# A change to a kernel

A Trainium2 kernel in raw Bass for eight cores. Each change is traced through the code before it is run; then its result is given, and at the end why.

## The inputs

From the reference program:

~~~python
D_MODEL = 2048
BATCH = 4
SEQ = 2048
DEPTH = 1
DEC_BATCH = 128
DEC_SEQ = 4
PAST_LEN = 16384
MIX_WIDTH = D_MODEL
C_CONV = MIX_WIDTH // 2
C_POOL = MIX_WIDTH - C_CONV
CONV_HEADS = 8
CONV_HEAD_DIM = C_CONV // CONV_HEADS
CONV_WIDTH = 31
POOL_WINDOWS = (2, 4, 8, 16)
N_POOL_GROUPS = len(POOL_WINDOWS)
POOL_GROUP = C_POOL // N_POOL_GROUPS
MAX_WINDOW = max(POOL_WINDOWS)
D_FF = 4 * D_MODEL
N_META = 16
EPS = 1e-6
def setup_inputs(seed: int = 0) -> dict:
    key = jax.random.key(seed)
    ks = jax.random.split(key, 20)
    f32 = jnp.float32
    n = lambda k, s, sc: jax.random.normal(k, s, f32) * sc
    return {
        "x_prompt": n(ks[0], (BATCH, SEQ, D_MODEL), 1.0),
        "x_sample": n(ks[1], (DEC_BATCH, DEC_SEQ, D_MODEL), 1.0),
        "state_conv": n(ks[2], (DEPTH, DEC_BATCH, CONV_WIDTH - 1, C_CONV), 0.5),
        "state_pool": n(ks[3], (DEPTH, DEC_BATCH, MAX_WINDOW - 1, C_POOL), 1.0),
        "meta_tokens": n(ks[4], (N_META, D_MODEL), 1.0),
        "norm_mix_g": 1.0 + n(ks[5], (DEPTH, D_MODEL), 0.02),
        "w_in": n(ks[6], (DEPTH, D_MODEL, 2 * C_CONV + C_POOL), D_MODEL ** -0.5),
        "w_dw": n(ks[7], (DEPTH, CONV_WIDTH, C_CONV), CONV_WIDTH ** -0.5),
        "b_dw": n(ks[8], (DEPTH, C_CONV), 0.02),
        "conv_ln_g": 1.0 + n(ks[9], (DEPTH, C_CONV), 0.02),
        "conv_ln_b": n(ks[10], (DEPTH, C_CONV), 0.02),
        "w_pool": n(ks[11], (DEPTH, N_POOL_GROUPS, POOL_GROUP, POOL_GROUP), POOL_GROUP ** -0.5),
        "pool_scale": 1.0 + n(ks[12], (DEPTH, C_POOL), 0.1),
        "w_out": n(ks[13], (DEPTH, C_CONV + C_POOL, D_MODEL), (C_CONV + C_POOL) ** -0.5),
        "norm_ffn_g": 1.0 + n(ks[14], (DEPTH, D_MODEL), 0.02),
        "w_up": n(ks[15], (DEPTH, D_MODEL, D_FF), D_MODEL ** -0.5),
        "w_down": n(ks[16], (DEPTH, D_FF, D_MODEL), D_FF ** -0.5),
        "final_norm_g": 1.0 + n(ks[17], (D_MODEL,), 0.02),
    }
~~~

## The kernel

This version passes the check below. Parts that the changes do not touch are left out, as marked.

~~~python
import contextlib
import numpy as np
import concourse.bass as bass
import concourse.mybir as mybir
from concourse.bass_utils import run_bass_kernel_spmd
F32 = mybir.dt.float32
BF16 = mybir.dt.bfloat16
AF = mybir.ActivationFunctionType
ALU = mybir.AluOpType
D = 2048
NPR = 1024
NH = 30
NS = 64
NSEQ = 16
PC = NH + NPR
NCOL = PC + NS
NTOK = NPR + NS
CC = 1024
DFF = 8192
EPS = 1e-6
WINDOWS = (2, 4, 8, 16)
UW = 1608
RW = 1600
XW = PC + NSEQ * 19
NR = 9
ARENA_BYTES = 212800
def bc(ap, dims):
    return bass.AP(ap.tensor, ap.offset, [list(ap.ap[0])] + [list(d) for d in dims])
TB = [(0, 512), (512, 512), (1024, 94)]
TBK = [(0, 512), (512, 512), (1024, 64)]
FIRST = [("g", 0), ("a", 0), ("g", 1), ("a", 1), ("g", 2)]
MAIN = [("x", 7), ("x", 6), ("cv", 0), ("g", 3), ("ln", 0), ("a", 3), ("cv", 1), ("x", 5), ("ln", 1), ("g", 4),
        ("cv", 2), ("a", 4), ("ln", 2), ("pm", 3), ("x", 4), ("cv", 3), ("g", 5), ("ln", 3), ("a", 5), ("cv", 4), ("pm", 2), ("g", 6),
        ("ln", 4), ("a", 6), ("cv", 5), ("x", 3), ("ln", 5), ("g", 7), ("cv", 6), ("a", 7), ("ln", 6), ("x", 2), ("x", 1),
        ("cv", 7), ("x", 0), ("pm", 1), ("ln", 7), ("pm", 0)]
CHUNKS = FIRST + [("a", 2)] + [it for it in MAIN if it[0] in "gax"]
MIXED = [("a", 2, 0), ("g", 0, 2), ("a", 2, 1), ("a", 0, 2), ("g", 1, 2), ("a", 1, 2), ("g", 2, 2), ("a", 2, 2)]
ROW = {"a": 0, "g": CC, "x": 2 * CC}
GATE_ORDER = [(j, tb) for tb in range(3) for j in range(3)] + [(j, tb) for j in range(3, 8) for tb in range(3)]
def build():
    nc = bass.Bass("TRN2", target_bir_lowering=False)
    dr = lambda n, s, k="ExternalInput": nc.dram_tensor(n, s, F32, kind=k).ap()
    xs0_d = dr("xs0", [8, 128, 1024])
    xs1_d = dr("xs1", [8, 128, 1024])
    xs2_d = dr("xs2", [128, 16 * 94])
    xr_d = dr("xr", [4, 128, 4 * NTOK])
    win_d = dr("w_in", [24, 128, D])
    wout_d = dr("w_out", [16, 128, D])
    wup_d = dr("w_up", [64, 128, D])
    wdn_d = dr("w_down", [64, 128, D])
    wpool_d = dr("w_pool", [128, 4 * 2 * 256])
    gv_d = dr("gv", [128, 48])
    prm_d = dr("prm", [128, 32])
    tap_d = dr("tap", [128, 8 * 4 * 8])
    i32_d = dr("i32", [128, 32])
    uch_d = dr("uch", [8, 128, NSEQ * 34])
    xph_d = dr("xph", [8, 128, NSEQ * 19])
    sc_d = dr("sc", [NSEQ, 30, CC])
    sp_d = dr("sp", [NSEQ, 15, CC])
    y_d = dr("y", [128, 16, NTOK], "ExternalOutput")
    uo_d = dr("uo", [128, 8 * 94], "ExternalOutput")
    xo_d = dr("xo", [128, 8 * 94], "ExternalOutput")
    nch_d = dr("nch", [NSEQ, 26, CC], "ExternalOutput")
    nph_d = dr("nph", [NSEQ, 11, CC], "ExternalOutput")
    with contextlib.ExitStack() as st:
        arena = st.enter_context(nc.sbuf_tensor("arena", [128, ARENA_BYTES // 4], F32))
        psum = st.enter_context(nc.psum_tensor("psum", [128, 8, 512], F32))
        sem = lambda n: st.enter_context(nc.semaphore(n))
        def view(off, dtype, nelem):
            nb = nelem * (4 if dtype == F32 else 2)
            assert off % 4 == 0 and nb % 4 == 0 and off + nb <= ARENA_BYTES, (off, nb)
            v = arena[:, off // 4:(off + nb) // 4]
            return v if dtype == F32 else v.bitcast(dtype)
        cur = [0]
        def alloc(nbytes):
            o = cur[0]
            cur[0] += (nbytes + 31) // 32 * 32
            return o
# ... lines 79 to 82 left out
        o_xfp = alloc(8 * 94 * 4)
        o_ring = alloc(NR * 4096)
        o_ht = alloc(16 * NCOL * 2)
        o_hc = alloc(16 * NTOK * 2)
        o_p = alloc(32768 + 3 * UW * 2)
        o_z = alloc(8 * NTOK * 4 + 3 * 2048 + NTOK * 4)
        assert cur[0] <= ARENA_BYTES, cur[0]
        o_u = o_p + 32768
        o_c32 = o_z + 4 * RW * 2 + 64
        o_v = o_c32 + 2 * NTOK * 4
        o_cb = o_v + NTOK * 4
        o_wt = o_cb + 2 * NTOK * 2
        o_sig = o_wt + 2 * 2048
        assert o_sig + 2 * NCOL * 4 <= o_z + 8 * NTOK * 4 + 3 * 2048 + NTOK * 4
        onesf = view(o_onesf, F32, 128)
        onesb = view(o_onesb, BF16, 128)
        GV = view(o_gv, F32, 48).rearrange("p (k c) -> p k c", k=3)
        PRM = view(o_prm, F32, 32).rearrange("p (j k) -> p j k", j=8)
        TAP = view(o_tap, F32, 256).rearrange("p (j k) -> p j k", j=8)
        I32 = view(o_i32, F32, 32)
        EPSC = view(o_eps, F32, 1)
        WP = view(o_wp, BF16, 2048).rearrange("p (g k d) -> p g k d", g=4, k=2)
        RSB = view(o_rs, F32, NCOL)
        UFP = view(o_ufp, F32, 752).rearrange("p (j t) -> p j t", j=8)
        XFP = view(o_xfp, F32, 752).rearrange("p (j t) -> p j t", j=8)
        RING = [view(o_ring + s * 4096, BF16, D) for s in range(NR)]
        W16 = [r.rearrange("p (c e) -> p c e", c=16) for r in RING]
        W8 = [r.rearrange("p (c e) -> p c e", c=8) for r in RING]
        HT = view(o_ht, BF16, 16 * NCOL).rearrange("p (c t) -> p c t", c=16)
        H2T = view(o_ht, BF16, 16 * NTOK).rearrange("p (c t) -> p c t", c=16)
        HC = view(o_hc, BF16, 16 * NTOK).rearrange("p (c t) -> p c t", c=16)
        AT = view(o_hc, BF16, 8 * NTOK).rearrange("p (c t) -> p c t", c=8)
# ... lines 115 to 117 left out
        SQA = [view(o_z + 6016 + s * 2048, F32, 512) for s in range(4)]
        SQ2 = view(o_z + 6016 + 8192, F32, 16 * 94)
        ACCA = view(o_z + 6016 + 8192 + 6016, F32, NCOL)
        XB = [view(o_p + s * XW * 4, F32, XW) for s in range(2)]
        SAB = [view(o_p + (2 + s) * XW * 4, F32, XW) for s in range(2)]
        PD = [view(o_p + 4 * XW * 4 + s * XW * 2, BF16, XW) for s in range(4)]
        U = [view(o_u + s * UW * 2, BF16, UW) for s in range(3)]
        R = [view(o_z + q * RW * 2, BF16, RW) for q in range(4)]
        C32 = [view(o_c32 + s * NTOK * 4, F32, NTOK) for s in range(2)]
        V = view(o_v, F32, NTOK)
        CB = view(o_cb, BF16, NTOK)
        CSQ = view(o_cb + NTOK * 2, BF16, NTOK)
        WT = [view(o_wt + s * 2048, BF16, 1024).rearrange("p (q k m) -> p q k m", q=4, k=8) for s in range(2)]
        SIG = [view(o_sig + s * NCOL * 4, F32, NCOL) for s in range(2)]
        X1 = [view(o_p + d * NTOK * 4, F32, NTOK) for d in range(8)] + [view(o_z + d * NTOK * 4, F32, NTOK) for d in range(8)]
        X1Q = [view(o_p, F32, 4 * NTOK), view(o_p + 16 * NTOK, F32, 4 * NTOK), view(o_z, F32, 4 * NTOK), view(o_z + 16 * NTOK, F32, 4 * NTOK)]
        RR = [view(o_z + 8 * NTOK * 4 + s * 2048, F32, 512) for s in range(3)]
        ACC = view(o_z + 8 * NTOK * 4 + 3 * 2048, F32, NTOK)
        def bank(b, n=512):
            return psum[:, b, 0:n]
        units, RANK = {}, {}
        reader_of, count = [], {"act": 0, "dve": 0}
        def unit(name, engine):
            units[name] = len(reader_of)
            count[engine] += 1
            reader_of.append((engine, count[engine]))
            RANK[name] = count[engine]
        for kind, j in FIRST[:2]:
            unit((kind, j, 0), "dve")
        unit(("ss", 0, 0), "act")
        for kind, j in FIRST[2:]:
            unit((kind, j, 0), "dve")
        for kind, j in FIRST:
# ... lines 151 to 155 left out
        for kind, j in MAIN:
            for tb in range(3):
                if kind in "gax":
                    unit((kind, j, tb), "dve")
                if kind == "cv":
                    unit((kind, j, tb), "act")
                if kind == "ln":
                    unit(("mu", j, tb), "dve")
                    unit(("e2", j, tb), "dve")
                if kind == "pm":
                    for oc in range(2):
                        unit((kind, j, oc, tb), "act")
        WO_ORDER = [(d, tb) for d in range(14) for tb in range(3)] + [(d, tb) for tb in range(3) for d in (14, 15)]
        DN_LAST = [(d, tb) for tb in range(3) for d in range(16)]
        SS_AFTER = {(1, 1): 0, (7, 2): 1, (15, 2): 2}
        for d, tb in WO_ORDER:
            unit(("wo", d, tb), "dve")
        for g in range(8):
            for f in range(8):
                for tb in range(3):
                    if g == 0 and f == 0:
                        unit(("ss", 1, tb), "act")
                    unit(("up", g, f, tb), "dve")
            if g < 7:
                for d in range(16):
                    for tb in range(3):
                        unit(("dn", g, d, tb), "dve")
            else:
                for d, tb in DN_LAST:
                    unit(("dn", g, d, tb), "dve")
                    if (d, tb) in SS_AFTER:
                        unit(("ss", 2, SS_AFTER[(d, tb)]), "act")
        def done(name):
            return units[name] + 1
        LAST = [done((kind, j, 2)) for kind, j in CHUNKS]
        LAST += [done(("wo", d, 2)) for d in range(16)]
        for g in range(8):
            LAST += [done(("up", g, f, 2)) for f in range(8)]
            LAST += [done(("dn", g, 2 * i + 1, 2)) for i in range(8)]
        BLK_WO, BLK_UP = 24, 40
        GI = {jt: n + 1 for n, jt in enumerate(GATE_ORDER)}
        RSI = {}
        for k in range(3):
            for tb in range(3):
                RSI[(k, tb)] = 3 * k + tb + 1
        s_unit = sem("unit_done")
        s_read = {"act": sem("act_read_bank"), "dve": sem("dve_read_bank")}
        s_w = [sem("w_in%d" % i) for i in range(NR)]
        s_x0 = [sem("x0_in%d" % i) for i in range(8)]
        s_x1 = [sem("x1_in%d" % i) for i in range(8)]
        s_x2 = sem("x2_in")
        s_gv, s_par, s_wp = sem("gv_in"), sem("par_in"), sem("wp_in")
        s_hist = [sem("hist_in%d" % i) for i in range(3)]
        s_xh = [sem("xhist_in%d" % i) for i in range(2)]
        s_xr = [sem("xr_in%d" % i) for i in range(4)]
        s_r = sem("r_in")
        s_const = sem("const_ready")
        s_sq, s_acc = sem("square"), sem("sum_step")
        s_hta, s_htd = sem("ht_act"), sem("ht_dve")
        s_ln0, s_rs = sem("ln_of_ss"), sem("rs_ready")
        s_sig, s_sgr = sem("sigmoid"), sem("sig_rs")
        s_u, s_xb, s_pstep, s_pool = sem("u_done"), sem("xb_done"), sem("pool_step"), sem("pool_done")
        s_wt, s_cb, s_m2 = sem("wt_ready"), sem("cb_ready"), sem("mu_sq")
        s_lv, s_rstd, s_z, s_sg, s_ct = sem("ln_v"), sem("rstd"), sem("z_ready"), sem("silu_gate"), sem("ct_ready")
        s_h2, s_at = sem("h2_ready"), sem("at_done")
        s_y, s_out, s_copy = sem("y_ready"), sem("y_out"), sem("hist_out")
        def sync_program():
            eng = nc.sync
            eng.dma_start(out=GV, in_=gv_d.rearrange("p (k c) -> p k c", k=3)).then_inc(s_gv, 16)
            for i in range(8):
                eng.dma_start(out=XS0[:, 2 * i:2 * i + 2, :], in_=xs0_d[i].rearrange("p (c t) -> p c t", c=2)).then_inc(s_x0[i], 16)
            eng.wait_ge(s_w[3], 16)
            eng.dma_start(out=XS2, in_=xs2_d.rearrange("p (c t) -> p c t", c=16)).then_inc(s_x2, 16)
            for i in range(8):
                eng.dma_start(out=XS1[:, 2 * i:2 * i + 2, :], in_=xs1_d[i].rearrange("p (c t) -> p c t", c=2)).then_inc(s_x1[i], 16)
            eng.dma_start(out=PRM, in_=prm_d.rearrange("p (j k) -> p j k", j=8)).then_inc(s_par, 16)
            eng.dma_start(out=TAP, in_=tap_d.rearrange("p (j k) -> p j k", j=8)).then_inc(s_par, 16)
            eng.dma_start(out=I32, in_=i32_d).then_inc(s_par, 16)
            def load_xhist(k):
                if k == 0:
                    eng.wait_ge(s_acc, 34)
                    eng.wait_ge(s_hta, 16)
                if k >= 2:
                    eng.wait_ge(s_pool, k - 1)
                eng.dma_start(out=XB[k % 2][:, PC:XW], in_=xph_d[7 - k]).then_inc(s_xh[k % 2], 16)
            def load_r(j):
                eng.wait_ge(s_read["dve"], max(RANK[("a", j, tb)] for tb in range(3)))
                eng.wait_ge(s_u, j + 1)
                if j >= 1:
                    eng.wait_ge(s_unit, done(("cv", j - 1, 2)))
                for q in range(4):
                    eng.dma_start(out=R[q], in_=bc(U[j % 3][32 * q:32 * q + 32, :], [[2, 4], [1, RW]])).then_inc(s_r, 16)
            load_xhist(0)
            load_xhist(1)
            load_r(0)
            for kind, j in MAIN:
                if kind == "cv" and j < 7:
                    load_r(j + 1)
                if kind == "x" and 7 - j + 1 >= 2 and j > 0:
                    load_xhist(7 - j + 1)
            eng.wait_ge(s_pool, 8)
            eng.dma_start(out=X1Q[0], in_=xr_d[0]).then_inc(s_xr[0], 16)
            eng.wait_ge(s_unit, done(("pm", 0, 1, 2)))
            eng.wait_ge(s_r, 64 * 8)
            eng.dma_start(out=X1Q[1], in_=xr_d[1]).then_inc(s_xr[1], 16)
            eng.wait_ge(s_ct, 8)
            eng.dma_start(out=X1Q[2], in_=xr_d[2]).then_inc(s_xr[2], 16)
            eng.dma_start(out=X1Q[3], in_=xr_d[3]).then_inc(s_xr[3], 16)
            eng.wait_ge(s_unit, done(("wo", 15, 2)))
            eng.dma_start(out=uo_d, in_=UFP.rearrange("p j t -> p (j t)")).then_inc(s_out, 16)
            eng.dma_start(out=xo_d, in_=XFP.rearrange("p j t -> p (j t)")).then_inc(s_out, 16)
            eng.dma_start(out=nch_d, in_=sc_d[:, 4:30, :]).then_inc(s_copy, 16)
            eng.dma_start(out=nph_d, in_=sp_d[:, 4:15, :]).then_inc(s_copy, 16)
            n_out = 2
            for tb, (c0, n) in enumerate(TBK):
                for d in range(0, 16, 2):
                    eng.wait_ge(s_y, 16 * tb + d + 2)
                    src = X1Q[d // 4].rearrange("p (d t) -> p d t", d=4)[:, d % 4:d % 4 + 2, c0:c0 + n]
                    eng.dma_start(out=y_d[:, d:d + 2, c0:c0 + n], in_=src).then_inc(s_out, 16)
                    n_out += 1
            eng.wait_ge(s_out, 16 * n_out)
            eng.wait_ge(s_copy, 32)
        def gpsimd_program():
            eng = nc.gpsimd
            def load_w(b):
                if b < BLK_WO:
                    kind, j = CHUNKS[b]
                    src = win_d[b]
                elif b < BLK_UP:
                    src = wout_d[b - BLK_WO]
                else:
                    g, i = divmod(b - BLK_UP, 16)
                    src = wup_d[8 * g + i] if i < 8 else wdn_d[8 * g + i - 8]
                if b >= NR:
                    eng.wait_ge(s_unit, LAST[b - NR])
                eng.dma_start(out=RING[b % NR], in_=src).then_inc(s_w[b % NR], 16)
            def load_hist(j):
                if j >= 3:
                    eng.wait_ge(s_r, 64 * (j - 2))
                eng.dma_start(out=U[j % 3][:, PC:PC + NSEQ * 34], in_=uch_d[j]).then_inc(s_hist[j % 3], 16)
            def sig_times_rs(j, tb):
                c0, n = TB[tb]
                eng.wait_ge(s_sig, GI[(j, tb)])
                eng.tensor_tensor(out=SIG[j % 2][:, c0:c0 + n], in0=SIG[j % 2][:, c0:c0 + n], in1=RSB[:, c0:c0 + n], op=ALU.mult
                                  ).then_inc(s_sgr, 1)
# ... lines 301 to 324 left out
            for n in range(6):
                load_w(NR + n)
            n = 6
            for kind, j in MAIN:
# ... lines 329 to 331 left out
                if kind in "gax":
                    load_w(NR + n)
                    n += 1
                if kind == "cv" and j + 3 < 8:
                    load_hist(j + 3)
            for b in range(NR + n, 168):
                load_w(b)
        def tensor_program():
            eng = nc.tensor
            def begin(name):
                n = units[name]
                if n >= 8:
                    engine, rank = reader_of[n - 8]
                    eng.wait_ge(s_read[engine], rank)
                return n % 8
            def weights(b):
                eng.wait_ge(s_w[b % NR], 16 * (b // NR + 1))
                return b % NR
            def proj(name, slot, tb):
                c0, n = TB[tb]
                b = begin(name)
                for c in range(16):
                    ins = eng.matmul(bank(b, n), W16[slot][:, c, :], HT[:, c, c0:c0 + n], start=(c == 0), stop=(c == 15))
                ins.then_inc(s_unit, 1)
            def sum_squares(k, tb, src, steps):
                c0, n = (TBK if k else TB)[tb]
                b = begin(("ss", k, tb))
                eng.wait_ge(s_acc, steps)
                eng.matmul(bank(b, n), onesf, src[:, c0:c0 + n], start=True, stop=True).then_inc(s_unit, 1)
            eng.wait_ge(s_const, 6)
            slot = weights(0)
            b = begin((FIRST[0][0], FIRST[0][1], 0))
            for c in range(16):
                if c % 2 == 0:
                    eng.wait_ge(s_hta, c // 2 + 1)
                else:
                    eng.wait_ge(s_htd, c // 2 + 1)
                ins = eng.matmul(bank(b), W16[slot][:, c, :], HT[:, c, 0:512], start=(c == 0), stop=(c == 15))
            ins.then_inc(s_unit, 1)
            for n in range(1, 5):
                kind, j = FIRST[n]
                proj((kind, j, 0), weights(n), 0)
                if n == 1:
                    sum_squares(0, 0, ACCA, 15)
            for c in range(16):
                if c % 2 == 0:
                    eng.wait_ge(s_hta, 8 + c // 2 + 1)
                else:
                    eng.wait_ge(s_htd, 9 + c // 2 + 1)
                for n in range(5):
                    kind, j = FIRST[n]
                    b = begin((kind, j, 1)) if c == 0 else units[(kind, j, 1)] % 8
                    ins = eng.matmul(bank(b), W16[n][:, c, :], HT[:, c, 512:1024], start=(c == 0), stop=(c == 15))
                    if c == 15:
                        ins.then_inc(s_unit, 1)
            sum_squares(0, 1, ACCA, 34)
            sum_squares(0, 2, ACCA, 34)
            slot = weights(5)
            for name in MIXED:
                proj(name, CHUNKS.index(name[:2]), name[2])
            def conv(j):
                eng.wait_ge(s_wt, j + 1)
                eng.wait_ge(s_r, 64 * (j + 1))
                for tb, (c0, n) in enumerate(TBK):
                    b = begin(("cv", j, tb))
                    for k in range(8):
                        o = c0 + 8 * (k // 2) + k % 2
                        for q in range(4):
                            dst = psum[32 * q:32 * q + 32, b, 0:n]
                            if tb < 2:
                                rhs = R[q][:, o:o + n]
                            else:
                                dst = dst.rearrange("p (s t) -> p s t", s=NSEQ)
                                rhs = bc(R[q][:, PC - 1024 + o:], [[34, NSEQ], [1, 4]])
                            ins = eng.matmul(dst, WT[j % 2][:, q, k, :], rhs, start=(k == 0), stop=(k == 7))
                    ins.then_inc(s_unit, 1)
            def layer_norm(j):
                eng.wait_ge(s_cb, 6 * j + 6)
                for tb, (c0, n) in enumerate(TBK):
                    b = begin(("mu", j, tb))
                    eng.matmul(bank(b, n), onesb, CB[:, c0:c0 + n], start=True, stop=True).then_inc(s_unit, 1)
                    b = begin(("e2", j, tb))
                    eng.matmul(bank(b, n), onesb, CSQ[:, c0:c0 + n], start=True, stop=True).then_inc(s_unit, 1)
            def pool_mm(gi):
                eng.wait_ge(s_wp, 16)
                eng.wait_ge(s_pool, 8 - 2 * gi)
                for tb, (c0, n) in enumerate(TBK):
                    for oc in range(2):
                        b = begin(("pm", gi, oc, tb))
                        for kc in range(2):
                            src = PD[(7 - 2 * gi - kc) % 4]
                            if tb < 2:
                                out, rhs = bank(b, n), src[:, NH + c0:NH + c0 + n]
                            else:
                                out = bank(b, n).rearrange("p (s t) -> p s t", s=NSEQ)
                                rhs = bc(src[:, PC + 15:], [[19, NSEQ], [1, 4]])
                            ins = eng.matmul(out, WP[:, gi, kc, oc * 128:(oc + 1) * 128], rhs, start=(kc == 0), stop=(kc == 1))
                        ins.then_inc(s_unit, 1)
            n = 6
            for kind, j in MAIN:
                if kind in "gax":
                    slot = weights(n)
                    n += 1
                    for tb in range(3):
                        proj((kind, j, tb), slot, tb)
                if kind == "cv":
                    conv(j)
                if kind == "ln":
                    layer_norm(j)
                if kind == "pm":
                    pool_mm(j)
            def out_part(d, tb, slot, chunks, first, last):
                c0, n = TBK[tb]
                b = begin(("wo", d, tb)) if first else units[("wo", d, tb)] % 8
                for c in chunks:
                    ins = eng.matmul(bank(b, n), W16[slot][:, c, :], HC[:, c, c0:c0 + n], start=(first and c == chunks[0]),
                                     stop=(last and c == chunks[-1]))
                if last:
                    ins.then_inc(s_unit, 1)
            eng.wait_ge(s_ct, 7)
            eng.wait_ge(s_read["act"], RANK[("pm", 1, 1, 2)])
            most = [0, 1, 2, 3, 4, 5, 6] + list(range(10, 16))
            for d in range(2):
                slot = weights(BLK_WO + d)
                for tb in range(3):
                    out_part(d, tb, slot, most, True, False)
            eng.wait_ge(s_ct, 8)
            eng.wait_ge(s_read["act"], RANK[("pm", 0, 1, 2)])
            for d in range(2):
                for tb in range(3):
                    out_part(d, tb, (BLK_WO + d) % NR, [7, 8, 9], False, True)
            for d, tb in WO_ORDER[6:]:
                out_part(d, tb, weights(BLK_WO + d) if tb == 0 else (BLK_WO + d) % NR, list(range(16)), True, True)
            for g in range(8):
                for f in range(8):
                    slot = weights(BLK_UP + 16 * g + f)
                    for tb, (c0, n) in enumerate(TBK):
                        if g == 0 and f == 0:
                            sum_squares(1, tb, ACC, ACC_STEP[(1, 15, tb)])
                            eng.wait_ge(s_h2, WO_ORDER.index((15, tb)) + 1)
                        b = begin(("up", g, f, tb))
                        for c in range(16):
                            ins = eng.matmul(bank(b, n), W16[slot][:, c, :], H2T[:, c, c0:c0 + n], start=(c == 0), stop=(c == 15))
                        ins.then_inc(s_unit, 1)
                def down(d, tb):
                    c0, n = TBK[tb]
                    slot = weights(BLK_UP + 16 * g + 8 + d // 2)
                    if d == 0:
                        eng.wait_ge(s_at, 24 * g + 21 + tb + 1)
                    b = begin(("dn", g, d, tb))
                    for f in range(8):
                        lhs = W8[slot][:, f, 128 * (d % 2):128 * (d % 2) + 128]
                        ins = eng.matmul(bank(b, n), lhs, AT[:, f, c0:c0 + n], start=(f == 0), stop=(f == 7))
                    ins.then_inc(s_unit, 1)
                if g < 7:
                    for d in range(16):
                        for tb in range(3):
                            down(d, tb)
                else:
                    for d, tb in DN_LAST:
                        down(d, tb)
# ... lines 493 to 495 left out
        ACC_STEP, SQ_STEP = {}, {}
# ... lines 497 to 504 left out
        def scalar_program():
            eng = nc.scalar
            def got(name):
                eng.wait_ge(s_unit, done(name))
                return units[name] % 8
            def rsqrt_row(k, tb):
                c0, n = (TBK if k else TB)[tb]
                i = RSI[(k, tb)]
                b = got(("ss", k, tb))
                eng.activation(out=RSB[:, c0:c0 + n], in_=bank(b, n), func=AF.Ln, scale=1.0 / D, bias=EPSC).then_inc(s_read["act"], 1)
                eng.wait_ge(s_read["act"], RANK[("ss", k, tb)])
                eng.activation(out=RSB[:, c0:c0 + n], in_=RSB[:, c0:c0 + n], func=AF.Exp, scale=-0.5).then_inc(s_rs, 1)
            def prepare(tb, src, s_in, base):
                for c in range(16):
# ... lines 519 to 522 left out
                    if c == 0:
                        dst = ACCA[:, 512 * tb:512 * tb + 512]
                    else:
                        dst = SQA[c % 4]
                        if c >= 5:
                            eng.wait_ge(s_acc, (0 if tb == 0 else 19) + c - 4)
                        elif tb == 1:
                            eng.wait_ge(s_acc, 15)
                    eng.activation(out=dst, in_=src[:, c, :], func=AF.Square).then_inc(s_sq, 1)
            def sigmoid(j, tb):
                c0, n = TB[tb]
                eng.wait_ge(s_read["dve"], RANK[("g", j, tb)])
                eng.activation(out=SIG[j % 2][:, c0:c0 + n], in_=SIG[j % 2][:, c0:c0 + n], func=AF.Sigmoid).then_inc(s_sig, 1)
            tables = lambda name: eng.preload_act_table_set(name)
            LOGEXP, SIGM = "natural_log_exp_and_others", "sigmoid_and_others"
# ... lines 538 to 557 left out
            def conv_out(j):
                bias = PRM[:, j, 0:1]
                if j >= 2:
                    eng.wait_ge(s_ct, j - 1)
                if j >= 1:
                    eng.wait_ge(s_unit, done(("e2", j - 1, 2)))
                for tb, (c0, n) in enumerate(TBK):
                    b = got(("cv", j, tb))
                    eng.activation(out=CB[:, c0:c0 + n], in_=bank(b, n), func=AF.Identity, bias=bias).then_inc(s_cb, 1)
                    eng.activation(out=CSQ[:, c0:c0 + n], in_=bank(b, n), func=AF.Square, bias=bias).then_inc(s_cb, 1)
                    eng.activation(out=C32[j % 2][:, c0:c0 + n], in_=bank(b, n), func=AF.Identity, bias=bias
                                   ).then_inc(s_read["act"], 1)
            def norm_stats(j):
                if j >= 1:
                    eng.wait_ge(s_ct, j)
                for tb, (c0, n) in enumerate(TBK):
                    b = got(("mu", j, tb))
                    eng.activation(out=V[:, c0:c0 + n], in_=bank(b, n), func=AF.Square).then_inc(s_m2, 1)
                tables(LOGEXP)
                eng.wait_ge(s_read["dve"], RANK[("e2", j, 2)])
                eng.activation(out=V, in_=V, func=AF.Ln, bias=EPSC).then_inc(s_lv, 1)
                eng.wait_ge(s_lv, j + 1)
                eng.activation(out=V, in_=V, func=AF.Exp, scale=-0.5).then_inc(s_rstd, 1)
                tables(SIGM)
            def silu_gate(j):
                eng.wait_ge(s_z, j + 1)
                eng.activation(out=V, in_=C32[j % 2], func=AF.Sigmoid, bias=PRM[:, j, 2:3]).then_inc(s_sg, 1)
            due = None
            for kind, j in MAIN:
                if kind == "g":
                    sigmoid(j, 0)
                    sigmoid(j, 1)
                if kind in "gax" and due is not None:
                    silu_gate(due)
                    due = None
                if kind == "g":
                    sigmoid(j, 2)
                if kind == "cv":
                    conv_out(j)
                if kind == "ln":
                    norm_stats(j)
                    due = j
                if kind == "pm":
                    for tb, (c0, n) in enumerate(TBK):
                        for oc in range(2):
                            b = got(("pm", j, oc, tb))
                            jo = 2 * j + oc
                            eng.activation(out=HC[:, 8 + jo, c0:c0 + n], in_=bank(b, n), func=AF.Identity, scale=PRM[:, jo, 3:4]
                                           ).then_inc(s_read["act"], 1)
            silu_gate(7)
            tables(LOGEXP)
            def square(k, d, tb):
                c0, n = TBK[tb]
                i = SQ_STEP[(k, d, tb)]
                if d == 0:
                    dst = ACC[:, c0:c0 + n]
                else:
                    dst = RR[i % 3][:, 0:n]
                    if SQ_STEP[(k, d, tb)] > 36:
                        eng.wait_ge(s_acc, ACC_BEFORE[i - 3])
                eng.activation(out=dst, in_=X1[d][:, c0:c0 + n], func=AF.Square).then_inc(s_sq, 1)
            ACC_BEFORE = {i: ACC_STEP[key] for key, i in SQ_STEP.items()}
            for d, tb in WO_ORDER:
                c0, n = TBK[tb]
                eng.wait_ge(s_read["dve"], RANK[("wo", d, tb)])
                eng.activation(out=H2T[:, d, c0:c0 + n], in_=X1[d][:, c0:c0 + n], func=AF.Identity, scale=GV[:, 1, d:d + 1]
                               ).then_inc(s_h2, 1)
                square(1, d, tb)
            for g in range(8):
                for f in range(8):
                    for tb, (c0, n) in enumerate(TBK):
                        k = 24 * g + 3 * f + tb
                        if g == 0 and f == 0:
                            rsqrt_row(1, tb)
                        eng.wait_ge(s_read["dve"], RANK[("up", g, f, tb)])
# ... lines 633 to 639 left out
        def vector_program():
            eng = nc.vector
            def got(name):
                eng.wait_ge(s_unit, done(name))
                return units[name] % 8
            acc_n = [0]
            def add_square(dst, src, i):
                eng.wait_ge(s_sq, i)
                if acc_n[0]:
                    eng.wait_ge(s_acc, acc_n[0])
                eng.tensor_tensor(out=dst, in0=dst, in1=src, op=ALU.add).then_inc(s_acc, 1)
                acc_n[0] += 1
            def prepare(tb, src, s_in, base):
                for c in range(16):
                    if tb == 1 and c == 8:
                        gate(2, 0)
                    if c % 2 == 1:
                        eng.wait_ge(s_in[c // 2], 16)
                        eng.tensor_scalar(out=HT[:, c, 512 * tb:512 * tb + 512], in0=src[:, c, :], scalar1=GV[:, 0, c:c + 1],
                                          scalar2=None, op0=ALU.mult).then_inc(s_htd, 1)
                    if c >= 1:
                        add_square(ACCA[:, 512 * tb:512 * tb + 512], SQA[c % 4], base + c + 1)
            def prepare_last():
                eng.wait_ge(s_x2, 16)
                eng.tensor_tensor(out=HT[:, :, 1024:NCOL], in0=XS2, in1=bc(GV[:, 0, :], [[1, 16], [0, 94]]), op=ALU.mult
                                  ).then_inc(s_htd, 1)
                for h in (8, 4, 2, 1):
                    eng.wait_ge(s_sq, 17)
                    eng.wait_ge(s_acc, acc_n[0])
                    dst = SQ2[:, 0:94 * h] if h > 1 else ACCA[:, 1024:NCOL]
                    eng.tensor_tensor(out=dst, in0=SQ2[:, 0:94 * h], in1=SQ2[:, 94 * h:188 * h], op=ALU.add).then_inc(s_acc, 1)
                    acc_n[0] += 1
            def gate(j, tb):
                c0, n = TB[tb]
                b = got(("g", j, tb))
                eng.wait_ge(s_rs, RSI[(0, tb)])
                if j >= 2:
                    eng.wait_ge(s_read["dve"], RANK[("a", j - 2, tb)])
                eng.tensor_tensor(out=SIG[j % 2][:, c0:c0 + n], in0=bank(b, n), in1=RSB[:, c0:c0 + n], op=ALU.mult
                                  ).then_inc(s_read["dve"], 1)
            def glu(j, tb):
# ... lines 681 to 714 left out
            def pooling(j):
# ... lines 716 to 731 left out
                if k >= 4:
                    eng.wait_ge(s_unit, done(("pm", (11 - k) // 2, 1, 2)))
                eng.scalar_tensor_tensor(out=PD[k % 4][:, NH:XW], in0=src[:, NH:XW], scalar=1.0 / w, in1=X[:, NH:XW],
                                         op0=ALU.mult, op1=ALU.subtract).then_inc(s_pool, 1)
            def taps(j):
                if j >= 2:
                    eng.wait_ge(s_unit, done(("cv", j - 2, 2)))
                eng.tensor_tensor(out=WT[j % 2].rearrange("p q k m -> p (q k) m"), in0=bc(I32, [[0, 32], [1, 32]]),
                                  in1=bc(TAP[:, j, :], [[1, 32], [0, 32]]), op=ALU.mult).then_inc(s_wt, 1)
            def centre(j):
                for tb, (c0, n) in enumerate(TBK):
                    be = got(("e2", j, tb))
                    bm = units[("mu", j, tb)] % 8
                    eng.wait_ge(s_m2, 3 * j + tb + 1)
                    eng.wait_ge(s_read["act"], RANK[("cv", j, tb)])
                    eng.tensor_tensor(out=C32[j % 2][:, c0:c0 + n], in0=C32[j % 2][:, c0:c0 + n], in1=bank(bm, n), op=ALU.subtract
                                      ).then_inc(s_read["dve"], 1)
                    eng.tensor_tensor(out=V[:, c0:c0 + n], in0=bank(be, n), in1=V[:, c0:c0 + n], op=ALU.subtract
                                      ).then_inc(s_read["dve"], 1)
            def normalise(j):
                eng.wait_ge(s_rstd, j + 1)
                eng.wait_ge(s_read["dve"], RANK[("e2", j, 2)])
                eng.scalar_tensor_tensor(out=C32[j % 2], in0=C32[j % 2], scalar=PRM[:, j, 1:2], in1=V, op0=ALU.mult, op1=ALU.mult
                                         ).then_inc(s_z, 1)
            def silu(j):
                eng.wait_ge(s_sg, j + 1)
                eng.scalar_tensor_tensor(out=HC[:, j, :], in0=C32[j % 2], scalar=PRM[:, j, 2:3], in1=V, op0=ALU.add, op1=ALU.mult
                                         ).then_inc(s_ct, 1)
            eng.wait_ge(s_gv, 16)
# ... lines 761 to 770 left out
            for kind, j, tb in MIXED:
                if kind == "g":
                    gate(j, tb)
                else:
                    glu(j, tb)
            eng.wait_ge(s_par, 48)
            taps(0)
            taps(1)
            due = None
            for kind, j in MAIN:
                if kind in "gax":
                    step = {"g": gate, "a": glu, "x": pool_in}[kind]
                    step(j, 0)
                    if due is not None:
                        normalise(due)
                    step(j, 1)
                    step(j, 2)
                    if due is not None:
                        silu(due)
                        due = None
                    if kind == "x":
                        pooling(j)
                if kind == "ln":
                    centre(j)
                    due = j
                    if j + 2 < 8:
                        taps(j + 2)
            normalise(7)
            silu(7)
            def mix_add(name, d, tb):
                c0, n = TBK[tb]
                b = got(name)
                eng.tensor_tensor(out=X1[d][:, c0:c0 + n], in0=bank(b, n), in1=X1[d][:, c0:c0 + n], op=ALU.add
                                  ).then_inc(s_read["dve"], 1)
            def take_square(k, d, tb):
                c0, n = TBK[tb]
                if d > 0:
                    i = SQ_STEP[(k, d, tb)]
                    add_square(ACC[:, c0:c0 + n], RR[i % 3][:, 0:n], i)
            for n, (d, tb) in enumerate(WO_ORDER):
                eng.wait_ge(s_xr[d // 4], 16)
                mix_add(("wo", d, tb), d, tb)
                if n >= 1:
                    take_square(1, *WO_ORDER[n - 1])
            take_square(1, *WO_ORDER[-1])
            for g in range(8):
                for f in range(8):
                    for tb, (c0, n) in enumerate(TBK):
                        k = 24 * g + 3 * f + tb
                        b = got(("up", g, f, tb))
                        if g == 0 and f == 0:
                            eng.wait_ge(s_rs, RSI[(1, tb)])
                            eng.wait_ge(s_acc, acc_n[0])
                        if k >= 3:
                            eng.wait_ge(s_at, k - 2)
                        eng.scalar_tensor_tensor(out=RR[k % 3][:, 0:n], in0=bank(b, n), scalar=0.0, in1=RSB[:, c0:c0 + n],
                                                 op0=ALU.max, op1=ALU.mult).then_inc(s_read["dve"], 1)
                if g < 7:
                    for d in range(16):
                        for tb in range(3):
                            eng.wait_ge(s_read["dve"], RANK[("dn", g - 1, d, tb) if g else ("wo", d, tb)])
                            mix_add(("dn", g, d, tb), d, tb)
            def scale_out(d, tb):
                c0, n = TBK[tb]
                eng.wait_ge(s_rs, RSI[(2, tb)])
                eng.wait_ge(s_read["dve"], RANK[("dn", 7, d, tb)])
                eng.scalar_tensor_tensor(out=X1[d][:, c0:c0 + n], in0=X1[d][:, c0:c0 + n], scalar=GV[:, 2, d:d + 1],
                                         in1=RSB[:, c0:c0 + n], op0=ALU.mult, op1=ALU.mult).then_inc(s_y, 1)
            for n, (d, tb) in enumerate(DN_LAST):
                eng.wait_ge(s_read["dve"], RANK[("dn", 6, d, tb)])
                mix_add(("dn", 7, d, tb), d, tb)
                if n >= 1:
                    take_square(2, *DN_LAST[n - 1])
                if tb == 1 and d >= 4:
                    scale_out(d - 4, 0)
                if tb == 2 and d % 4 == 3:
                    scale_out(12 + d // 4, 0)
            take_square(2, *DN_LAST[-1])
# ... lines 849 to 857 left out
_NC_CACHE = {}
def kernel(x_prompt, x_sample, state_conv, state_pool, meta_tokens, norm_mix_g, w_in, w_dw, b_dw,
# ... lines 860 to 878 left out
    for i in range(8):
        b, h = i // 2, i % 2
        if h == 0:
            halo = np.concatenate([np.zeros((NH - 16, D), np.float32), meta_tokens], axis=0)
        else:
            halo = x_prompt[b, NPR - NH:NPR]
        xin = np.concatenate([halo, x_prompt[b, h * NPR:(h + 1) * NPR], x_sample[16 * i:16 * i + 16].reshape(NS, D)], axis=0)
# ... lines 886 to 926 left out
~~~

## The check

Each version is built for the chip and then run in the instruction-level simulator with its race detector on. The run must end, and the outputs must be finite and agree with the reference within bounds. A version can fail by a data race, a semaphore race, a deadlock, NaN or inf, wrong values, a read of memory that it has not written, or a refusal by the build. The simulator fills memory that was never written with NaN and refuses most reads of bytes that still belong to an earlier tile.

## Change 1, to the kernel above

~~~diff
--- before.py
+++ after.py
@@ -32,7 +32,7 @@
 MAIN = [("x", 7), ("x", 6), ("cv", 0), ("g", 3), ("ln", 0), ("a", 3), ("cv", 1), ("x", 5), ("ln", 1), ("g", 4),
         ("cv", 2), ("a", 4), ("ln", 2), ("pm", 3), ("x", 4), ("cv", 3), ("g", 5), ("ln", 3), ("a", 5), ("cv", 4), ("pm", 2), ("g", 6),
         ("ln", 4), ("a", 6), ("cv", 5), ("x", 3), ("ln", 5), ("g", 7), ("cv", 6), ("a", 7), ("ln", 6), ("x", 2), ("x", 1),
-        ("cv", 7), ("x", 0), ("pm", 1), ("ln", 7), ("pm", 0)]
+        ("cv", 7), ("pm", 1), ("ln", 7), ("x", 0), ("pm", 0)]
 CHUNKS = FIRST + [("a", 2)] + [it for it in MAIN if it[0] in "gax"]
 MIXED = [("a", 2, 0), ("g", 0, 2), ("a", 2, 1), ("a", 0, 2), ("g", 1, 2), ("a", 1, 2), ("g", 2, 2), ("a", 2, 2)]
 ROW = {"a": 0, "g": CC, "x": 2 * CC}
@@ -207,7 +207,7 @@
         s_gv, s_par, s_wp = sem("gv_in"), sem("par_in"), sem("wp_in")
         s_hist = [sem("hist_in%d" % i) for i in range(3)]
         s_xh = [sem("xhist_in%d" % i) for i in range(2)]
-        s_xr = [sem("xr_in%d" % i) for i in range(4)]
+        s_xr = [sem("xr_in%d" % i) for i in range(7)]
         s_r = sem("r_in")
         s_const = sem("const_ready")
         s_sq, s_acc = sem("square"), sem("sum_step")
@@ -254,13 +254,14 @@
                 if kind == "x" and 7 - j + 1 >= 2 and j > 0:
                     load_xhist(7 - j + 1)
             eng.wait_ge(s_pool, 8)
-            eng.dma_start(out=X1Q[0], in_=xr_d[0]).then_inc(s_xr[0], 16)
+            for d in range(4):
+                eng.dma_start(out=X1[d], in_=xr_d[0, :, NTOK * d:NTOK * d + NTOK]).then_inc(s_xr[d], 16)
             eng.wait_ge(s_unit, done(("pm", 0, 1, 2)))
             eng.wait_ge(s_r, 64 * 8)
-            eng.dma_start(out=X1Q[1], in_=xr_d[1]).then_inc(s_xr[1], 16)
+            eng.dma_start(out=X1Q[1], in_=xr_d[1]).then_inc(s_xr[4], 16)
             eng.wait_ge(s_ct, 8)
-            eng.dma_start(out=X1Q[2], in_=xr_d[2]).then_inc(s_xr[2], 16)
-            eng.dma_start(out=X1Q[3], in_=xr_d[3]).then_inc(s_xr[3], 16)
+            eng.dma_start(out=X1Q[2], in_=xr_d[2]).then_inc(s_xr[5], 16)
+            eng.dma_start(out=X1Q[3], in_=xr_d[3]).then_inc(s_xr[6], 16)
             eng.wait_ge(s_unit, done(("wo", 15, 2)))
             eng.dma_start(out=uo_d, in_=UFP.rearrange("p j t -> p (j t)")).then_inc(s_out, 16)
             eng.dma_start(out=xo_d, in_=XFP.rearrange("p j t -> p (j t)")).then_inc(s_out, 16)
@@ -427,6 +428,15 @@
                                 rhs = bc(src[:, PC + 15:], [[19, NSEQ], [1, 4]])
                             ins = eng.matmul(out, WP[:, gi, kc, oc * 128:(oc + 1) * 128], rhs, start=(kc == 0), stop=(kc == 1))
                         ins.then_inc(s_unit, 1)
+            def out_part(d, tb, slot, chunks, first, last):
+                c0, n = TBK[tb]
+                b = begin(("wo", d, tb)) if first else units[("wo", d, tb)] % 8
+                for c in chunks:
+                    ins = eng.matmul(bank(b, n), W16[slot][:, c, :], HC[:, c, c0:c0 + n], start=(first and c == chunks[0]),
+                                     stop=(last and c == chunks[-1]))
+                if last:
+                    ins.then_inc(s_unit, 1)
+            most = [0, 1, 2, 3, 4, 5, 6] + list(range(10, 16))
             n = 6
             for kind, j in MAIN:
                 if kind in "gax":
@@ -438,23 +448,16 @@
                     conv(j)
                 if kind == "ln":
                     layer_norm(j)
-                if kind == "pm":
+                if kind == "pm" and j > 0:
                     pool_mm(j)
-            def out_part(d, tb, slot, chunks, first, last):
-                c0, n = TBK[tb]
-                b = begin(("wo", d, tb)) if first else units[("wo", d, tb)] % 8
-                for c in chunks:
-                    ins = eng.matmul(bank(b, n), W16[slot][:, c, :], HC[:, c, c0:c0 + n], start=(first and c == chunks[0]),
-                                     stop=(last and c == chunks[-1]))
-                if last:
-                    ins.then_inc(s_unit, 1)
             eng.wait_ge(s_ct, 7)
             eng.wait_ge(s_read["act"], RANK[("pm", 1, 1, 2)])
-            most = [0, 1, 2, 3, 4, 5, 6] + list(range(10, 16))
-            for d in range(2):
-                slot = weights(BLK_WO + d)
-                for tb in range(3):
-                    out_part(d, tb, slot, most, True, False)
+            for tb in range(2):
+                out_part(0, tb, weights(BLK_WO), most, True, False)
+            pool_mm(0)
+            out_part(0, 2, BLK_WO % NR, most, True, False)
+            for tb in range(3):
+                out_part(1, tb, weights(BLK_WO + 1), most, True, False)
             eng.wait_ge(s_ct, 8)
             eng.wait_ge(s_read["act"], RANK[("pm", 0, 1, 2)])
             for d in range(2):
@@ -808,7 +811,7 @@
                     i = SQ_STEP[(k, d, tb)]
                     add_square(ACC[:, c0:c0 + n], RR[i % 3][:, 0:n], i)
             for n, (d, tb) in enumerate(WO_ORDER):
-                eng.wait_ge(s_xr[d // 4], 16)
+                eng.wait_ge(s_xr[d if d < 4 else 3 + d // 4], 16)
                 mix_add(("wo", d, tb), d, tb)
                 if n >= 1:
                     take_square(1, *WO_ORDER[n - 1])
~~~

### Trace

1. Hunks in order.
 - `MAIN` tail: from cv7, x0, pm1, ln7, pm0 to cv7, pm1, ln7, x0, pm0. It alters unit numbers, banks, ranks and the order in the tensor, scalar and vector loops over `MAIN`.
 - `s_xr`: 4 semaphores become 7.
 - Sync: the `X1Q[0]` load becomes four loads into `X1[0..3]` on `s_xr[0..3]`; the others use `s_xr[4..6]`.
 - Tensor: `out_part` and `most` move above the loop, and `pool_mm(0)` leaves the loop.
 - Tensor: wo(0,0) and wo(0,1) partials come before `pool_mm(0)`, then wo(0,2) and wo(1,·).
 - Vector: the `s_xr` index becomes `d if d < 4 else 3 + d // 4`.

2. Weights. `CHUNKS` filters `MAIN` by "gax". x0 was the last such item and still is, so block 23 remains x0 and `n` in the tensor loop is unchanged. `load_w` follows the same filtered order. Part of `gpsimd_program` and all of `pool_in` are left out and not guessed at.

3. Banks with the new issue order. Units now end: ln7 (mu0, e2 0, mu1, e2 1, mu2, e2 2), x0 (3 units), pm0 (6 units), wo(0,0). Let x0 tb0 be unit X.
 - pm0 takes X+3..X+8, and wo(0,0) is X+9, wo(0,1) is X+10, wo(0,2) is X+11.
 - `begin` for wo(0,0) waits on the reader of X+1 (x0 tb1), and wo(0,1) on X+2 (x0 tb2). Both are issued earlier.
 - wo(0,2) waits on X+3, the first pm0 unit, which the new code places before it. wo(1,0..2) wait on X+4..X+6, also pm0.
 - pm0's six units wait on e2 0, mu1, e2 1, mu2, e2 2 and x0 tb0.
 
 No wait points forward. The eight units pm0 plus wo(0,0..1) occupy eight different banks, so the open partial sums are not overwritten.

4. Does early issue upset the `s_unit` count? `out_part(..., True, False)` has `last` False and makes no increment. The next increments are pm0's six, then wo(0,0) when finished. That matches the unit numbers, and all come from the tensor queue, whose matmuls complete in program order by the Trainium skill's TensorE page. It closes.

5. Partial inputs. `most` is chunks 0..6 and 10..15. pm0 writes `HC[:, 8 + jo]` for jo 0 and 1, so chunks 8 and 9 are excluded, as is 7. `s_ct` 7 covers 0..6 and `RANK[("pm", 1, 1, 2)]` covers 10 and 11. The accumulation starts with chunk 0 and ends with `[7, 8, 9]`; chunks 7 to 9 wait on `s_ct` 8 and pm0's last read.

6. Residual loads. `X1[d]` starts at `o_p + d*NTOK*4`, and each source slice has 1088 columns, as the destination has. The four cover the same 17408 bytes as `X1Q[0]`. Index on the reader: d=3 gives 3, d=4 gives 4, d=8 gives 5, d=15 gives 6, so seven semaphores each get 16 once. It closes.

7. Waits on the moved pieces. `pool_mm(1)` waits `s_pool` 6, met by pooling of x2 without x0. `layer_norm(7)` waits `s_cb` 48, from `conv_out(7)`, earlier on scalar. `norm_stats(7)` comes after pm1's reads on scalar, and PE issues pm1 before ln7. The last `load_xhist` is at x1, unaffected. No cycle is seen here.

8. What does an x after ln7 do to `due`? Scalar at ln7: `norm_stats(j)`, `due = j`, so due is 7. At x0: `if kind in "gax" and due is not None: silu_gate(due)`, so `silu_gate(7)` is issued and due becomes None. After the loop the printed line `silu_gate(7)` stands unconditionally, and no hunk removes it.

 In the old order nothing in "gax" followed ln7, so the tail call was the only one. Now the call happens twice.

9. Vector likewise. At ln7 `centre(7)` sets due to 7. At x0: `step(j, 0)`, `normalise(7)`, two more steps, `silu(7)`, due None, then `pooling(0)`. After the loop come `normalise(7)` and `silu(7)` again.

 Does a wait hold the second round in order? Values after the first round: `s_rstd` 8, `s_z` 8, `s_sg` 8, `s_ct` 8. The second `normalise` waits `s_rstd` ≥ 8 and an old `e2` rank: both already met. The second `silu_gate` waits `s_z` ≥ 8: met by the first `normalise`. The second `silu` waits `s_sg` ≥ 8: met by the first `silu_gate`. So nothing pairs the second calls with each other.

10. Memory of the second round, j=7, so `C32[1]`, `V`, `HC[:, 7, :]`.
 - Vector's second `normalise` reads `V` and `C32[1]` and writes `C32[1]`.
 - Scalar's second `silu_gate` reads `C32[1]` and writes all of `V`. It follows pm0's evacuations on scalar, and pm0 on PE waits `s_pool` 8 from `pooling(0)`. That places it after pooling, but the second `normalise` comes after pooling on vector, with no edge to scalar in either direction.
 - Vector's second `silu` reads `V`, again with no edge to the second write of `V`.
 
 These are write/read pairs across two engines with nothing between them. The engines have independent streams ordered only by semaphores, as the Trainium skill's overview says.

11. More pairs. The tensor queue reads `HC[:, 7]` in `out_part(..., [7, 8, 9], ...)` after `s_ct` ≥ 8, which the first `silu` satisfies. The second `silu` then writes `HC[:, 7, :]` unordered with those matmuls.

 Sync waits `s_ct` 8, then fills `X1Q[2]`: bytes `o_z`+0..17408, with `X1Q[3]` up to 34816. `C32` starts at `o_z`+12864 and ends at 21568, and `V` ends at 25920. Those DMAs write under the second `normalise`, `silu_gate` and `silu`. The wait for pm0 done does not cover them, since pm0 precedes the second `silu_gate` and does not depend on the second vector calls.

12. Values. The second `normalise` multiplies the normalised `C32[1]` by the gain and by `V` again, where `V` is by then a sigmoid, a reciprocal deviation no longer. Chunk 7 of `HC` can therefore be rewritten with wrong numbers. This is later in effect than the unordered accesses.

13. Weighing. The bank juggling, the partial sums and the split residual loads close. The reorder makes the `due` mechanism run the last layer norm tail inside x0 while the fixed tail calls remain. Their waits are stale, so scalar and vector touch `V` and `C32[1]` unordered on every schedule, followed by `HC[:, 7]` against the matmuls and the `X1Q[2]`/`X1Q[3]` DMAs. No wait in the second round can hang, since all thresholds are already met. The forecast is that the race detector reports a data race, with wrong values behind it.

Verdict before the run: it fails with a data race (chance of passing: 3 in 100).

### Result

The version failed with a data race.

~~~text
RaceCondition: Single-core race (core 0)
READ(arena) without proper synchronization with prior op WRITE(arena) which is DVE instruction #256, but this READ is only synchronized with DVE instructions through #254.
Prior Instruction I-12791 : DVE TensorScalarPtr out=[dt.float32@arena_set+45992:[[53200, 128], [1, 1088]]] in=[dt.float32@arena_set+45992:[[53200, 128], [1, 1088]], dt.float32@arena_set+269:[[53200, 128], [1, 1]], dt.float32@arena_set+47080:[[53200, 128], [1, 1088]]] op0=AluOpType.mult reverse0=False op1=AluOpType.mult reverse1=False apply_transpose=False is_tensor_scalar_addr=False is_scalar_tensor_tensor=True is_tensor_tensor_scan=False negate_second_output=False  update:S[z_ready]++1
Current Instruction I-12793 : DVE TensorScalarPtr out=[dt.bfloat16@arena_set+52368:[[106400, 128], [1, 1088]]] in=[dt.float32@arena_set+45992:[[53200, 128], [1, 1088]], dt.float32@arena_set+270:[[53200, 128], [1, 1]], dt.float32@arena_set+47080:[[53200, 128], [1, 1088]]] op0=AluOpType.add reverse0=False op1=AluOpType.mult reverse1=False apply_transpose=False is_tensor_scalar_addr=False is_scalar_tensor_tensor=True is_tensor_tensor_scan=False negate_second_output=False  update:S[ct_ready]++1
~~~

## Trying a fix

Steps 8 to 10 found it. The `z_ready` write, DVE #256, is the second `normalise(7)`; the `ct_ready` read is the second `silu(7)`, ordered only through #254 because `s_sg` is already 8. A repair must drop all three tail calls, `silu_gate(7)` included.

~~~diff
--- before.py
+++ after.py
@@ -608,5 +608,4 @@
                             eng.activation(out=HC[:, 8 + jo, c0:c0 + n], in_=bank(b, n), func=AF.Identity, scale=PRM[:, jo, 3:4]
                                            ).then_inc(s_read["act"], 1)
-            silu_gate(7)
             tables(LOGEXP)
             def square(k, d, tb):
@@ -799,6 +798,4 @@
                     if j + 2 < 8:
                         taps(j + 2)
-            normalise(7)
-            silu(7)
             def mix_add(name, d, tb):
                 c0, n = TBK[tb]
~~~

The last layer norm tail then runs once, inside x0, with `s_z`, `s_sg` and `s_ct` each ending at 8, the value their readers wait for. `s_ct` 8 again follows the last use of `C32[1]` and `V`, so the `X1Q[2]` and `X1Q[3]` loads are covered. `silu_gate(7)` waits on `normalise(7)`, which needs only x0 tb0, so no cycle appears. The remaining risk is a second fault in the new order of pm0 and the partial sums, or in left-out lines of `pool_in` and `pooling`; it looks small. Chance of passing: 90 in 100.

The patched version passed the check.

The run confirms that the race is gone and that no further fault shows in the simulator; the patched version was not run on a chip. The patch cures the fault and gives up nothing of the change. The two hunks were not tested apart.

"A repair must drop all three tail calls" is too strong: keeping them and holding `due` = 7 back from x0 would also run each once. "needs only x0 tb0" is false: `normalise(7)` also waits for `s_rstd` and the rank of `("e2", 7, 2)`.

## Why change 1 failed

The rule, from the message and the Trainium skill's VectorE page: a read after a write on the Vector engine needs a wait or an explicit drain, and queue order does not supply it. A wait for at least a count orders nothing new once the same engine has met it in an earlier round and the semaphore has not been lowered since.

Before the change no "gax" item followed `("ln", 7)`, so `due` was never taken up for 7. The tail calls ran once, and `s_z` 8 and `s_sg` 8 tied `silu(7)` to `normalise(7)`.

A chip's results would be expected to be wrong as well, because the repeat recomputes finished data and rewrites `HC[:, 7]`. That page measured stale reads for a `[P,1]` statistic and for a copy of a tile's tail, not for a pass over all 1088 columns, so whether this `silu` would also read stale data is not settled.

The trace in hindsight. Steps 8 and 9 decided it and hold: the loop takes up `due` inside x0, the tail calls stay, and their thresholds of 8 are already met. Step 9's "nothing pairs the second calls with each other" is the reported fault. Step 10 then lists only pairs across engines and leaves out the reported one, which lies on Vector alone, so "Steps 8 to 10 found it" credits step 10 with too much.

The faults of steps 10 to 12 (`V`, `HC[:, 7]`, `X1Q[2]`, `X1Q[3]`) were not reported; the patched version lacks them because the second calls are gone. Its pass supports, in the simulator, what steps 3 to 7 found on banks, partial sums, residual loads and waits. Step 2 touches left-out loader lines and says so.

To carry over. When a schedule list is reordered, check any work deferred through a variable such as `due` against the fixed calls after the loop, and test whether the repeated calls' waits are already met by the first round, same-engine pairs included.
